# A change to a kernel

A Trainium2 kernel in raw Bass. Each change is traced through the code before it is run; then its result is given, and at the end why.

## The inputs

From the reference program:

~~~python
D_MODEL = 1024
BATCH = 1
SEQ = 512
DEPTH = 2
DEC_BATCH = 8
DEC_SEQ = 1
PAST_LEN = 4096
PAGE_SIZE = 128
N_EVEN = (DEPTH + 1) // 2
N_ODD = DEPTH // 2
CHUNK = 64
CONV_W = 4
EPS = 1e-6
DN_HEADS = 4
DN_DK = 128
DN_DV = 128
DN_QK = DN_HEADS * DN_DK
DN_V = DN_HEADS * DN_DV
DN_CONV_DIM = 2 * DN_QK + DN_V
SSM_HEADS = 8
SSM_P = 64
SSM_INNER = SSM_HEADS * SSM_P
SSM_GROUPS = 2
SSM_N = 128
SSM_CONV_DIM = SSM_INNER + 2 * SSM_GROUPS * SSM_N
MIX_EVEN = DN_V + SSM_INNER
IN_EVEN = DN_CONV_DIM + 2 * DN_HEADS + DN_V + SSM_INNER + SSM_CONV_DIM + SSM_HEADS
GLA_HEADS = 4
GLA_DK = 128
GLA_DV = 256
GLA_K = GLA_HEADS * GLA_DK
GLA_V = GLA_HEADS * GLA_DV
GLA_LR = 16
GLA_NORMALIZER = 16.0
IN_ODD = 2 * GLA_K + 2 * GLA_V + GLA_LR
PEER_HEADS = 8
PEER_DQ = 256
PEER_NKEYS = 128
PEER_TOPK = 16
PEER_N = PEER_NKEYS * PEER_NKEYS
PEER_BLOCK = 256
kernel_name = "hybrid_gdn_ssd_gla_peer_step"
~~~

The reference program's inputs, by name, type and shape:

~~~text
x_prompt: float32 [1, 512, 1024]
x_sample: float32 [8, 1, 1024]
state_dn_conv: float32 [1, 8, 3, 1536]
state_dn: float32 [1, 8, 4, 128, 128]
state_ssm_conv: float32 [1, 8, 3, 1024]
state_ssm: float32 [1, 8, 8, 64, 128]
state_gla: float32 [1, 8, 4, 128, 256]
ln_mix: float32 [2, 1024]
ln_ffn: float32 [2, 1024]
ln_final: float32 [1024]
w_in_even: float32 [1, 1024, 3600]
w_out_even: float32 [1, 1024, 1024]
dn_conv_w: float32 [1, 4, 1536]
dn_a_log: float32 [1, 4]
dn_dt_bias: float32 [1, 4]
dn_norm_w: float32 [1, 128]
ssm_conv_w: float32 [1, 4, 1024]
ssm_conv_b: float32 [1, 1024]
ssm_a_log: float32 [1, 8]
ssm_dt_bias: float32 [1, 8]
ssm_d: float32 [1, 8]
ssm_norm_w: float32 [1, 512]
w_in_odd: float32 [1, 1024, 3088]
gla_w_gate2: float32 [1, 16, 512]
gla_b_gate: float32 [1, 512]
gla_norm_w: float32 [1, 256]
w_out_odd: float32 [1, 1024, 1024]
peer_w_q: float32 [2, 1024, 2048]
peer_keys1: float32 [2, 8, 128, 128]
peer_keys2: float32 [2, 8, 128, 128]
peer_u: float32 [2, 16384, 1024]
peer_v: float32 [2, 16384, 1024]
~~~

## The kernel

This version passes the check below. Parts that the changes do not touch are left out, as marked.

~~~python
import concourse.bass as bass
from concourse import mybir
from contextlib import ExitStack
P = 128
D = 1024
KD = D // P
NP_TOK = 512
NS_TOK = 8
T = 520
EPS = 1e-6
NKEY = 128
TOPK = 16
PH = 8
NEXP = NKEY * NKEY
NPICK = PH * TOPK
RING = 7
SMALL = 8
DIAGS = 4
WSLOTS = 3
STEPS = 138
LEVELS = 7
GC = 32
BIG = 1e30
IDENT, ONES, CAUSAL, STRICT, LEVEL0 = 0, 1, 2, 3, 4
GLAMASK = LEVEL0 + LEVELS
NMASK = GLAMASK + 1
NLOADS = 11
GEMMS = [("even_in", 28), ("even_out", 8), ("query0", 16), ("odd_in", 24), ("odd_out", 8), ("query1", 16)]
BLOCKS = dict(GEMMS)
BASE = {name: sum(b for _, b in GEMMS[:k]) for k, (name, _) in enumerate(GEMMS)}
NBLOCKS = sum(BLOCKS.values())
S = 4
PAIR_AT = (0, 256)
PAIR_N = (256, 264)
MAXN = 264
TILE_AT = (0, 128, 256, 384, 512)
ROWS = (P, P, P, P, NS_TOK)
ORDER = [(name, p) for names in (("even_in", "even_out", "query0"), ("odd_in", "odd_out", "query1"))
         for p in range(2) for name in names]
FIRST_BLOCK = {k: sum(BLOCKS[n] for n, _ in ORDER[:i]) for i, k in enumerate(ORDER)}
UNITS = [(L, t) for L in range(2) for t in (0, 1, S, 2, 3)]
COUNT = [NS_TOK if t == S else NPICK for _, t in UNITS]
FIRST = [sum(COUNT[:u]) for u in range(len(UNITS) + 1)]
HSLOT = (0, 1, 0, 1, 2)
BEFORE = {u: [v for v in range(u) if HSLOT[UNITS[v][1]] == HSLOT[UNITS[u][1]]][-1:] for u in range(len(UNITS))}
END = 1 << 30
EVEN_B, ODD_A, ODD_B = 0, 260, 521
RATE = 6
TOPK_AT = [(-1, 1, -1), (0, 5, 127), (209, 6, 255), (237, 6, 263), (264, 5, 391),
           (423, 3, 519), (521, 5, 647), (723, 6, 775), (751, 6, 783), (785, 3, 911)]
def even_slot(p, off):
    return min(EVEN_B + off, FIRST[2] - 1) if p else -1
def odd_slot(p, off):
    return min(ODD_B + off, FIRST[7] - 1) if p else min(ODD_A + off, FIRST[5] - 1)
def topk_slot(u, off):
    at, _, limit = TOPK_AT[u]
    return -1 if u == 0 else min(at + off, limit)
def step_off(u, i):
    return 5 + i // TOPK_AT[u][1]
def done_off(j):
    return (KD * j + KD - 1) // RATE
E_NORM, E_IN, E_GATE, E_L2, E_SCAN, E_SCAN_LEN = 0, 8, 46, 52, 56, 37
E_SAMPLE, E_MIX, E_OUT, E_QUERY = 130, 162, 169, 186
O_NORM, O_IN, O_GK, O_SCAN, O_SCAN_LEN = 0, 13, 46, 54, 18
O_SAMPLE = 90
O_MIX, O_OUT, O_QUERY = (91, 130), (99, 138), (116, 155)
class Strand:
    def __init__(self, work):
        self.work = work
        self.slot = next(work, END)
    def upto(self, now):
        while self.slot <= now:
            self.slot = next(self.work, END)
def build_program(nc, io):
    f32, u32 = mybir.dt.float32, mybir.dt.uint32
    ALU = mybir.AluOpType
    ACT = mybir.ActivationFunctionType
    X = mybir.AxisListType.X
    with ExitStack() as ctx:
        def sb(name, shape, dt=f32):
            return ctx.enter_context(nc.sbuf_tensor(name, shape, dt))
        sems = {}
        def sem(name):
            if name not in sems:
                sems[name] = ctx.enter_context(nc.semaphore(name))
            return sems[name]
# ... lines 87 to 90 left out
        iota = sb("iota", [P, TOPK])
        oneh = sb("oneh", [P, NS_TOK * NS_TOK])
        eps = sb("eps", [P, 4])
        conv_w = sb("conv_w", [P, 20, 4])
# ... lines 95 to 101 left out
        ps = ctx.enter_context(nc.psum_tensor("ps", [P, 8, 512], f32))
        ident = masks[:, IDENT, :]
        ones = masks[:, ONES, :]
        causal = masks[:, CAUSAL, :]
        def mask4(k):
            return masks[:, k:k + 1, :].to_broadcast([P, 4, P])
        def bank4(bank):
            return ps[:, bank, :].rearrange("p (h i) -> p h i", h=4)
        ring = sb("ring", [P, RING, 2 * D])
        htok = sb("htok", [P, 3, D])
        otok = sb("otok", [P, D])
        diag = sb("diag", [P, DIAGS, P])
        picked = sb("picked", [P, 2, NPICK], u32)
        gates = sb("gates", [P, 2, NPICK])
        ids = sb("ids", [P, 2, NPICK])
        tail_gate = sb("tail_gate", [P, NS_TOK])
        tail_pick = sb("tail_pick", [P, NS_TOK], u32)
        pre = sb("pre", [P, SMALL])
        act_v = sb("act_v", [P, SMALL])
        gated = sb("gated", [P, SMALL])
        hT = sb("hT", [P, KD, MAXN])
        state = sb("state", [P, 1024])
# ... lines 124 to 126 left out
        KEEP = 8912
        keep = sb("keep", [P, KEEP])
        SCRATCH = 11400
        scratch = sb("scratch", [P, SCRATCH])
        class Region:
            def __init__(self, of, size, at=0):
                self.of, self.at, self.end = of, at, size
            def take(self, *shape, dt=f32):
# ... lines 135 to 140 left out
                if dt != f32:
                    v = v.bitcast(dt)
                if len(shape) == 2:
                    v = v.rearrange("p (a b) -> p a b", a=shape[0])
                if len(shape) == 3:
# ... lines 146 to 227 left out
        FINAL = ((0, 256, 7, 792), (256, 128, 9, 916), (384, 136, 10, END - 1))
        def norm_no(k, p):
            return 8 + p if k == 4 else 4 * (k // 2) + 2 * p + k % 2
        def norm_cols(k, p):
            return FINAL[p][0:2] if k == 4 else (PAIR_AT[p], PAIR_N[p])
        def norm_slot(k, p):
            if k == 4:
                return lambda off: FINAL[p][3] + off if p < 2 else END - 1
            if k < 2:
                base = E_NORM if k == 0 else E_OUT
                return lambda off: even_slot(p, base + off)
            base = O_NORM if k == 2 else O_OUT[p]
            return lambda off: odd_slot(p, base + off)
        def square_off(k, c):
            return c if k % 2 == 0 else done_off(c) + 1
        def even_scan(n):
            return lambda off: even_slot(n // 2, E_SCAN + E_SCAN_LEN * (n % 2) + off)
        def odd_scan(n):
            return lambda off: odd_slot(n // 2, O_SCAN + O_SCAN_LEN * (n % 2) + off)
        block = ctx.enter_context(nc.Block())
        @block.sync
        def _(sp):
            n = 0
            for dst, src in ((masks[:, :, :], io["masks"]), (xT[:, :, :], io["xT"]), (ln[:, :, :], io["ln"]),
# ... lines 252 to 255 left out
                             (a_log[:, :], io["a_log"].to_broadcast([P, 12]))):
                sp.dma_start(dst, src).then_inc(sem("params"), 16)
                n += 1
            assert n == NLOADS
# ... lines 260 to 267 left out
        def _(pool):
            LAG = RING
            def even(p):
                def at(off):
                    return even_slot(p, off + LAG)
# ... lines 273 to 280 left out
                for n in (2 * p, 2 * p + 1):
                    slot = even_scan(n)
                    for l in range(1, LEVELS):
                        yield -1 if not p else slot(8 + 2 * (l - 1) + LAG)
                        pool.wait_ge(sem("n_ready"), n + 1)
                        if 6 * n + l > 4:
# ... lines 287 to 309 left out
                def at(off):
                    return odd_slot(p, off + LAG)
# ... lines 312 to 330 left out
                yield at(O_QUERY[p])
                pool.wait_ge(sem("h_ready"), norm_no(3, p) + 1)
                pool.dma_start(keys, io["keys"][1]).then_inc(sem("keys_loaded"), 16)
            def mixers():
                for layer in (even, odd):
                    for p in range(2):
                        yield from layer(p)
                for p in range(3):
                    yield norm_slot(4, p)(20 + LAG)
                    pool.wait_ge(sem("h_ready"), norm_no(4, p) + 1)
                    c0, n = norm_cols(4, p)
                    pool.dma_start(io["o_y"][:, :, c0:c0 + n], y_out[p]).then_inc(sem("y_stored"), 16)
            pool.iota(iota[:, :], pattern=[[1, TOPK]], base=0, channel_multiplier=0,
                      allow_small_or_imprecise_dtypes=True).then_inc(sem("iota_ready"), 1)
            front = Strand(mixers())
            front.upto(-1)
            for u, (L, t) in enumerate(UNITS):
                if t == S:
                    pool.wait_ge(sem("tail_chosen"), L + 1)
                else:
                    pool.wait_ge(sem("chosen"), u + 1)
                for k in range(COUNT[u]):
                    g = FIRST[u] + k
                    index = tail_pick[:, k:k + 1] if t == S else picked[:, HSLOT[t], k:k + 1]
                    if g >= RING:
                        pool.wait_ge(sem("v_done"), g - RING + 1)
                    pool.indirect_dma_start(
                        out=ring[:, g % RING, :], out_offset=None, in_=io["uv"][L],
                        in_offset=bass.IndirectOffsetOnAxis(ap=index, axis=0)).then_inc(sem(f"uv_loaded{g % RING}"), 16)
                    front.upto(g)
            front.upto(END - 1)
            pool.wait_ge(sem("conv_stored"), 32)
            pool.wait_ge(sem("even_stored"), 64)
            pool.wait_ge(sem("gla_stored"), 16)
            pool.wait_ge(sem("gla_chunk_stored0"), 32)
            pool.wait_ge(sem("gla_chunk_stored1"), 32)
            pool.wait_ge(sem("y_stored"), 48)
        @block.tensor
        def _(pe):
            def mm(out, lhsT, rhs, start=True, stop=True):
                return pe.matmul(out, lhsT, rhs, start=start, stop=stop)
            def norm(k, p):
                n = norm_cols(k, p)[1]
                yield norm_slot(k, p)(square_off(k, KD - 1) + 1)
                pe.wait_ge(sem("squares_added"), (norm_no(k, p) + 1) * KD)
                mm(ps[:, 2, 0:n], ones, nacc[:, 0:n]).then_inc(sem("ssq_ready"), 1)
            def gemm(name, p, slot, off, norm):
                n = PAIR_N[p]
                yield slot(p, off)
                pe.wait_ge(sem("h_ready") if norm is not None else sem("mix_ready"),
                           norm_no(norm, p) + 1 if norm is not None else 2 * (name == "odd_out") + p + 1)
                for j in range(BLOCKS[name]):
                    b = FIRST_BLOCK[name, p] + j
# ... lines 384 to 392 left out
            def scan_even(n):
                slot = even_scan(n)
                at = 128 * (n % 2)
                def col(b):
                    return conv[:, b, at:at + P]
# ... lines 398 to 408 left out
                for h in range(4):
                    last = mm(ps[:, 6, h * P:(h + 1) * P], beta[:, n, h:h + 1].to_broadcast([P, P]), ident)
                last.then_inc(sem("rows_ready"), 1)
                yield slot(6)
# ... lines 413 to 422 left out
                for h in range(4):
                    last = pe.transpose(ps[:, 3, h * P:(h + 1) * P], col(4 + h), ident)
                last.then_inc(sem("kk_ready"), 1)
                yield slot(9)
                pe.wait_ge(sem("p0_ready"), n + 1)
                for h in range(4):
                    last = pe.transpose(ps[:, 7, h * P:(h + 1) * P], pmat[:, h, :], ident)
                last.then_inc(sem("x0_ready"), 1)
                yield slot(10)
                for h in range(4):
                    last = pe.transpose(ps[:, 4, h * P:(h + 1) * P], col(8 + h), ident)
                last.then_inc(sem("kk_ready"), 1)
                for l in range(1, LEVELS):
# ... lines 436 to 448 left out
                    if l == 2:
                        for j in range(2):
                            mm(ps[:, 5, j * P:(j + 1) * P], col(16 + j), col(18 + j))
                        for j in range(2):
                            pe.transpose(ps[:, 5, 256 + j * P:256 + (j + 1) * P], col(16 + j), ident)
                    if l == 3:
                        for b in range(4):
                            last = pe.transpose(ps[:, 6, b * P:(b + 1) * P], col(12 + b), ident)
                        last.then_inc(sem("ssm_mm"), 1)
                    if l < LEVELS - 1:
# ... lines 459 to 495 left out
            ROW_BANK = (2, 3, 6, 7)
            def sample_even():
                def slot(off):
                    return even_slot(1, E_SAMPLE + off)
# ... lines 500 to 632 left out
                def slot(off):
                    return odd_slot(1, O_SAMPLE + off)
# ... lines 635 to 659 left out
            def odd(p):
# ... lines 661 to 689 left out
                last.then_inc(sem("sums_ready"), 1)
                yield from gemm("odd_out", p, odd_slot, O_OUT[p], None)
                yield from norm(3, p)
                yield from gemm("query1", p, odd_slot, O_QUERY[p], 3)
            def mixers():
                pe.wait_ge(sem("params"), 16 * NLOADS)
                for layer in (even, odd):
                    for p in range(2):
                        yield from layer(p)
                for p in range(3):
                    yield from norm(4, p)
            def choice():
                for u, (L, t) in enumerate(UNITS):
                    rows, p = ROWS[t], t >= 2
                    at = TILE_AT[t] - PAIR_AT[p]
# ... lines 705 to 710 left out
                    if t == 3:
                        pe.wait_ge(sem("dotted"), FIRST[u - 1])
                    for k in range(2 * PH):
                        if k % 4 == 0:
# ... lines 715 to 719 left out
                    for c in range(KD):
                        last = pe.transpose(ps[0:rows, 4 + c // 4, (c % 4) * P:(c % 4 + 1) * P], hT[:, c, at:at + rows], ident)
                    last.then_inc(sem("htok_mm"), 1)
                    if t == S:
# ... lines 724 to 726 left out
                        for side in range(2):
                            last = pe.transpose(ps[:, 7, side * NS_TOK:(side + 1) * NS_TOK], ids[0:NS_TOK, side, :],
                                                ident[0:NS_TOK, 0:NS_TOK])
                        last.then_inc(sem("tail_mm"), 1)
            def spread(L, b):
                if b >= 2:
                    pe.wait_ge(sem("dotted"), FIRST[5 * L + 2] + b - 1)
                for h in range(2):
                    last = mm(ps[:, 4 + 2 * (b % 2) + h, :], ident[0:NS_TOK, b:b + 1].to_broadcast([NS_TOK, P]),
                              htok[0:NS_TOK, 2, 512 * h:512 * h + 512])
                last.then_inc(sem("spread"), 1)
            front, choose = Strand(mixers()), Strand(choice())
            front.upto(-1)
            choose.upto(-1)
            for u, (L, t) in enumerate(UNITS):
                if t == S:
                    pe.wait_ge(sem("tail_chosen"), L + 1)
                    pe.wait_ge(sem("htok_ready"), u + 2)
                    spread(L, 0)
                    spread(L, 1)
                if u:
                    pe.wait_ge(sem("added"), u)
                for k in range(COUNT[u]):
                    g = FIRST[u] + k
                    pe.wait_ge(sem("weighed"), g + 1)
                    for h in range(2):
                        if t == S:
                            out, weight = ps[0:NS_TOK, h, :], diag[:, g % DIAGS, 0:NS_TOK]
                        else:
                            out, weight = ps[:, h, :], diag[:, g % DIAGS, :]
                        last = mm(out, weight, ring[:, g % RING, D + 512 * h:D + 512 * h + 512], k == 0, k == COUNT[u] - 1)
                    last.then_inc(sem("v_done"), 1)
                    if t == S and k + 2 < NS_TOK:
                        spread(L, k + 2)
                    front.upto(g)
                    choose.upto(g)
                pe.wait_ge(sem("otok_ready"), u + 1)
                rows = ROWS[t]
                for c in range(KD):
                    out = ps[:, 0, c * rows:(c + 1) * rows] if t == S else ps[:, c // 4, (c % 4) * P:(c % 4 + 1) * P]
                    last = pe.transpose(out, otok[0:rows, c * P:(c + 1) * P], ident[0:rows, 0:rows])
                last.then_inc(sem("out_mm"), 1)
            front.upto(END - 1)
        @block.scalar
        def _(act):
            def f(out, in_, func, **k):
                return act.activation(out, in_, func, **k)
            def square(k, p, c):
                c0, n = norm_cols(k, p)
                q = norm_no(k, p)
                if k == 4:
                    act.wait_ge(sem("added"), FINAL[p][2])
                elif k % 2:
                    act.wait_ge(sem("gemm_free"), FIRST_BLOCK[("even_out", "odd_out")[k // 2], p] + c + 1)
                elif k:
                    act.wait_ge(sem("added"), (2, 5)[p])
                if q * KD + c > 1:
                    act.wait_ge(sem("squares_added"), q * KD + c - 1)
                f(nsq[:, c % 2, 0:n], xT[:, c, c0:c0 + n], ACT.Square).then_inc(sem("squares_ready"), 1)
            def root(k, p):
                n = norm_cols(k, p)[1]
                act.wait_ge(sem("ssq_ready"), norm_no(k, p) + 1)
                f(nrt[:, 0:n], ps[:, 2, 0:n], ACT.Sqrt, scale=1.0 / D, bias=eps[:, 0:1]).then_inc(sem("root_ready"), 1)
            def norm(k, p):
                slot = norm_slot(k, p)
                for c in range(KD):
                    yield slot(square_off(k, c))
                    square(k, p, c)
                yield slot(square_off(k, KD - 1) + 2)
                root(k, p)
            def copy(name, p, j, dst):
                b = FIRST_BLOCK[name, p] + j
                act.wait_ge(sem("gemm_done"), b + 1)
                f(dst, ps[:, 2 + b % 2, 0:PAIR_N[p]], ACT.Copy).then_inc(sem("gemm_free"), 1)
            def query_copies(L, p, slot, off):
                for j in range(2 * PH):
                    yield slot(p, off + done_off(j) + 1)
                    if p and j == 0:
                        for name, count in ((("even_stored", 64),), (("gla_chunk_stored0", 32), ("gla_chunk_stored1", 32)))[L]:
                            act.wait_ge(sem(name), count)
                    copy(f"query{L}", p, j, query[:, j, 0:PAIR_N[p]])
            def roots(count, out, in_, scale, e):
                act.wait_ge(sem("sums_ready"), count)
                f(out, in_, ACT.Sqrt, scale=scale, bias=eps[:, e:e + 1]).then_inc(sem("roots_ready"), 1)
            def scan_even(n):
                slot = even_scan(n)
# ... lines 813 to 817 left out
                for l in range(1, LEVELS):
                    yield slot(12 + 3 * (l - 1))
                    act.wait_ge(sem("vt_mm"), 6 * n + l)
                    f(vt, bank4(2), ACT.Copy).then_inc(sem("vt_ready"), 1)
                yield slot(29)
                act.wait_ge(sem("wt_mm"), n + 1)
                f(wt, bank4(7), ACT.Copy, scale=-1.0).then_inc(sem("wt_ready"), 1)
                yield slot(30)
                act.wait_ge(sem("vn_mm"), n + 1)
                f(vn, bank4(2), ACT.Copy).then_inc(sem("vn_ready"), 1)
            def even(p):
                n = PAIR_N[p]
                yield from norm(0, p)
                for j in range(28):
# ... lines 832 to 836 left out
                    else:
                        copy("even_in", p, j, gz[:, j - 20, 0:n])
                    if j % 4 == 1 and 4 < j < 24:
                        i = j // 4 - 1
                        act.wait_ge(sem("conv_done"), 20 * p + 4 * i + 4)
# ... lines 842 to 862 left out
                act.wait_ge(sem("gates_abs"), p + 1)
                f(g_abs[:, r], g_abs[:, r], ACT.Exp, scale=-1.0).then_inc(sem("gates_exp"), 1)
                if p == 0:
                    f(neg_a, a_log[:, :], ACT.Exp)
# ... lines 867 to 888 left out
            def scan_odd(n):
                slot = odd_scan(n)
                yield slot(1)
                act.wait_ge(sem("dm_ready"), n + 1)
                f(e_q, dm, ACT.Exp)
                f(e_k, dm, ACT.Exp, scale=-1.0)
                f(e_b, bt, ACT.Exp)
                f(dl, dl, ACT.Exp).then_inc(sem("exps_ready"), 1)
                yield slot(3)
                act.wait_ge(sem("v_mm"), n + 1)
                f(vtok, ps[:, 3:5, :].rearrange("p b (v i) -> p (b v) i", v=4), ACT.Copy).then_inc(sem("vtok_ready"), 1)
            def odd(p):
                n = PAIR_N[p]
# ... lines 902 to 907 left out
                act.wait_ge(sem("glr_ones"), p + 1)
                f(glrT[0:16, 0:n], ps[0:16, 4, 0:n], ACT.Copy).then_inc(sem("glr_ready"), 1)
                yield odd_slot(p, O_GK + 4)
                act.wait_ge(sem("gk_abs"), p + 1)
                f(gk2, gk2, ACT.Exp, scale=-1.0).then_inc(sem("act_gk"), 1)
                if p:
                    f(sm_a2, sm_a2, ACT.Exp, scale=-1.0).then_inc(sem("act_gk"), 1)
                act.wait_ge(sem("act_gk"), (1, 4)[p])
                f(gk2, gk2, ACT.Ln, bias=eps[:, 2:3]).then_inc(sem("act_gk"), 1)
                if p:
                    f(sm_a2, sm_a2, ACT.Ln, bias=eps[:, 2:3]).then_inc(sem("act_gk"), 1)
                    yield odd_slot(p, O_GK + 5)
                    act.wait_ge(sem("sm_gk"), 1)
                    f(sm_a, sm_a, ACT.Exp, scale=1.0 / 16).then_inc(sem("sm_alpha"), 1)
                for i in range(2):
                    yield from scan_odd(2 * p + i)
# ... lines 924 to 937 left out
            def mixers():
                act.wait_ge(sem("params"), 16 * NLOADS)
                act.wait_ge(sem("eps_ready"), 1)
                for layer in (even, odd):
                    for p in range(2):
                        yield from layer(p)
                for p in range(3):
                    yield from norm(4, p)
            def choice():
                for u, (L, t) in enumerate(UNITS):
                    rows = ROWS[t]
                    yield topk_slot(u, 4)
                    act.wait_ge(sem("score_mm"), u + 1)
                    if u:
                        act.wait_ge(sem("chosen"), u)
                    f(score[0:rows].rearrange("p (b k) i -> p b (k i)", b=4), ps[0:rows, 4:8, :], ACT.Copy)\
                        .then_inc(sem("score_ready"), 1)
                    yield topk_slot(u, 6)
                    act.wait_ge(sem("htok_mm"), u + 1)
                    for v in BEFORE[u]:
                        act.wait_ge(sem("dotted"), FIRST[v + 1])
                    f(htok[0:rows, HSLOT[t], :].rearrange("p (b i) -> p b i", b=2), ps[0:rows, 4:6, :], ACT.Copy)\
                        .then_inc(sem("htok_ready"), 1)
                    yield topk_slot(u, step_off(u, 122))
                    act.wait_ge(sem("best_diff"), u + 1)
                    f(diff[0:rows], diff[0:rows], ACT.Exp).then_inc(sem("best_exp"), 1)
            front, choose = Strand(mixers()), Strand(choice())
            front.upto(-1)
            choose.upto(-1)
            for u, (L, t) in enumerate(UNITS):
                for k in range(COUNT[u]):
                    g = FIRST[u] + k
                    s = g % SMALL
                    act.wait_ge(sem("dotted"), g + 1)
                    f(act_v[:, s:s + 1], pre[:, s:s + 1], ACT.Gelu_apprx_tanh).then_inc(sem("gelu_done"), 1)
                    act.wait_ge(sem("gelu_done"), g + 1)
                    gate = tail_gate[:, k:k + 1] if t == S else gates[:, HSLOT[t], k:k + 1]
                    f(gated[:, s:s + 1], act_v[:, s:s + 1], ACT.Copy, scale=gate).then_inc(sem("gated"), 1)
                    act.wait_ge(sem("gated"), g + 1)
                    if g >= DIAGS:
                        act.wait_ge(sem("v_done"), g - DIAGS + 1)
                    if t == S:
                        dst, src = diag[:, g % DIAGS, 0:NS_TOK], oneh[:, k * NS_TOK:(k + 1) * NS_TOK]
                    else:
                        dst, src = diag[:, g % DIAGS, :], ident
                    f(dst, src, ACT.Copy, scale=gated[:, s:s + 1]).then_inc(sem("weighed"), 1)
                    front.upto(g)
                    choose.upto(g)
                act.wait_ge(sem("v_done"), FIRST[u + 1])
                if u:
                    act.wait_ge(sem("out_mm"), u)
                rows = ROWS[t]
                f(otok[0:rows].rearrange("p (b i) -> p b i", b=2), ps[0:rows, 0:2, :], ACT.Copy).then_inc(sem("otok_ready"), 1)
            front.upto(END - 1)
        @block.vector
        def _(dve):
            tt, stt, tsc, cp = dve.tensor_tensor, dve.scalar_tensor_tensor, dve.tensor_scalar, dve.tensor_copy
            SUB, ADD, MUL = ALU.subtract, ALU.add, ALU.mult
            scale = float(P) ** -0.5
            def signal(name):
                dve.drain()
                dve.sem_inc(sem(name), 1)
            def bc(v, n):
                return v.rearrange("p (k a) -> p k a", a=1).to_broadcast([P, v.shape[1], n])
            def at_end(v):
                return v[:, :, P - 1:P]
            def add_square(k, p, c):
                n = norm_cols(k, p)[1]
                dve.drain()
                dve.wait_ge(sem("squares_ready"), norm_no(k, p) * KD + c + 1)
                if c == 0:
                    cp(nacc[:, 0:n], nsq[:, 0, 0:n]).then_inc(sem("squares_added"), 1)
                else:
                    tt(nacc[:, 0:n], nacc[:, 0:n], nsq[:, c % 2, 0:n], ADD).then_inc(sem("squares_added"), 1)
            def scale_rows(k, p):
                c0, n = norm_cols(k, p)
# ... lines 1014 to 1016 left out
                dve.wait_ge(sem("root_ready"), norm_no(k, p) + 1)
                if k == 0 and p or k == 2:
                    dve.wait_ge(sem("htok_mm"), (2, None, 5, 7)[k + p - (k == 0)] if k else 2)
                dve.reciprocal(nrt[:, 0:n], nrt[:, 0:n])
                dve.drain()
                out = y_out[p] if k == 4 else hT
                for c in range(KD):
                    if c == 4:
                        yield slot(off + 1)
                    last = stt(out[:, c, 0:n], xT[:, c, c0:c0 + n], ln[:, k, c:c + 1], nrt[:, 0:n], MUL, MUL)
                last.then_inc(sem("h_ready"), 1)
            def norm(k, p):
                slot = norm_slot(k, p)
                for c in range(KD):
                    yield slot(square_off(k, c) + 1)
                    add_square(k, p, c)
                yield from scale_rows(k, p)
            def residual(name, p, k):
                c0, n = PAIR_AT[p], PAIR_N[p]
                slot = norm_slot(k, p)
                for j in range(KD):
# ... lines 1038 to 1040 left out
                    x = xT[:, j, c0:c0 + n]
                    tt(x, ps[:, 2 + b % 2, 0:n], x, ADD).then_inc(sem("gemm_free"), 1)
                    if j:
                        add_square(k, p, j - 1)
# ... lines 1045 to 1047 left out
            def conv_block(p, j):
# ... lines 1049 to 1056 left out
                else:
                    cp(hist[:, j, :], x[:, 256:259])
                tsc(y, x[:, 3:259], conv_w[:, j, 3:4], conv_b[:, j:j + 1], MUL, ADD)
                for s in range(1, 4):
                    dve.drain()
                    last = stt(y, x[:, 3 - s:259 - s], conv_w[:, j, 3 - s:4 - s], y, MUL, ADD)
                last.then_inc(sem("conv_done"), 1)
            def conv_sample():
                def wcol(k):
                    return conv_w[:, :, k:k + 1].to_broadcast([P, 20, NS_TOK])
# ... lines 1067 to 1069 left out
                for k in range(3):
                    tt(tmp_c, buf_c[:, k], wcol(k), MUL)
                    dve.drain()
                    tt(acc_c, acc_c, tmp_c, ADD)
                    cp(new_c[:, k], x_new if k == 2 else buf_c[:, k + 1])
                    dve.drain()
                tt(conv[:, :, 256:264], acc_c, conv_b[:, :].rearrange("p (n a) -> p n a", a=1).to_broadcast([P, 20, NS_TOK]), ADD)
                signal("conv_done")
            def l2_scale(p, r):
                n = PAIR_N[p]
                for b in range(0, 4, 2):
                    yield even_slot(p, E_L2 + 2 + 2 * r + b // 2)
                    if b == 0:
                        dve.wait_ge(sem("roots_ready"), 4 * p + r + 1)
                    v = sq8[:, 4 * r + b:4 * r + b + 2, 0:n]
                    dve.reciprocal(v, v)
                    dve.drain()
                    x = conv[:, 4 * r + b:4 * r + b + 2, 0:n]
                    tt(x, x, v, MUL)
                signal("l2_done")
# ... lines 1090 to 1103 left out
            def gates_even_end(p):
                count = 2 + p
                r = slice(2 * p, 2 * p + count)
                dve.wait_ge(sem("gates_act"), p + 1)
                tt(g_sp[:, r], g_sp[:, r], g_abs[:, r], ADD)
                if p == 0:
                    tsc(neg_a, neg_a, -1.0, None, MUL)
                dve.drain()
                tt(g12[:, r], g_sp[:, r, 0:12], neg_a.rearrange("p (a c) -> p a c", a=1).to_broadcast([P, count, 12]), MUL)
                signal("g_ready")
            def scan_even(n):
                slot = even_scan(n)
                at = 128 * (n % 2)
                def cols(a, b):
                    return conv[:, a:b, at:at + P]
# ... lines 1119 to 1124 left out
                dve.drain()
                tsc(dec, dec, 0.0, None, ALU.min).then_inc(sem("dec_ready"), 1)
                tt(kb, cols(4, 8), bank4(6), MUL).then_inc(sem("kb_ready"), 1)
                yield slot(6)
# ... lines 1129 to 1194 left out
            ROW_BANK = (2, 3, 6, 7)
            def sample_even():
                def slot(off):
                    return even_slot(1, E_SAMPLE + off)
                S_ = slice(256, 264)
# ... lines 1200 to 1337 left out
            def chunks(v):
                return v.rearrange("p h (c i) -> p (h c) i", i=GC)
# ... lines 1340 to 1376 left out
            def sample_odd():
                def slot(off):
                    return odd_slot(1, O_SAMPLE + off)
                yield slot(0)
                tsc(sm_q, oproj[:, 0:4, 256:264], scale, None, MUL).then_inc(sem("sm_q_ready"), 1)
                dve.wait_ge(sem("sm_alpha"), 1)
                for q in range(4):
# ... lines 1384 to 1403 left out
            def mix_odd(p):
                n = PAIR_N[p]
                signal("mixed")
                for b in range(0, 4, 2):
# ... lines 1408 to 1411 left out
                    for k in range(2 * b, 2 * b + 4):
                        stt(hT[:, k, 0:n], hT[:, k, 0:n], head_w[:, 9 + k % 2:10 + k % 2], o_r[:, k // 2, 0:n], MUL, MUL)
                yield odd_slot(p, O_MIX[p] + 5)
                dve.wait_ge(sem("gz_ready"), 3 + p)
# ... lines 1416 to 1418 left out
            def odd(p):
                yield from norm(2, p)
                dve.memset(glrT[0:17, :], 1.0)
                signal("glr_ones")
                yield from gates_odd(p)
                for i in range(2):
                    yield from scan_odd(2 * p + i)
                if p:
                    yield from sample_odd()
                yield from mix_odd(p)
                yield from residual("odd_out", p, 3)
            def mixers():
                for c, v in enumerate((EPS, P * EPS, 1.0)):
                    dve.memset(eps[:, c:c + 1], v)
                dve.memset(g_raw, 0.0)
                dve.memset(oneh[:, :], 0.0)
                dve.drain()
                dve.memset(oneh[:, 0:NS_TOK * NS_TOK:NS_TOK + 1], 1.0)
                signal("eps_ready")
                dve.wait_ge(sem("params"), 16 * NLOADS)
# ... lines 1439 to 1443 left out
            def topk_step(u, i):
                L, t = UNITS[u]
                rows = ROWS[t]
                R = slice(0, rows)
                if i == 0:
                    dve.wait_ge(sem("score_ready"), u + 1)
                if i < 80:
                    part, k = divmod(i, 16)
                    src, vals, idx = score[R, k, :], topv[R, k, :], topi[R, k, :]
                elif 82 <= i < 122:
                    part, k = divmod(i - 82, 8)
                    src, vals, idx = cand[R, k, :], bests[R, k, :], bestj[R, k, :]
                else:
                    part, k = None, 0
                if k == 0:
                    dve.drain()
                if part == 0:
                    dve.max(vals[:, 0:8], src)
                elif part == 1:
                    dve.max_index(idx[:, 0:8], vals[:, 0:8], src)
                elif part == 2:
                    dve.match_replace(out=src, in_to_replace=vals[:, 0:8], in_values=src, imm_value=-3e38)
                elif part == 3:
                    dve.max(vals[:, 8:16], src)
                elif part == 4:
                    dve.max_index(idx[:, 8:16], vals[:, 8:16], src)
                elif i == 80:
                    cp(topf[R], topi[R])
                elif i == 81:
                    v = topv[R].rearrange("p (h s) a -> p h s a", s=2)
                    tt(cand[R].rearrange("p h (a b) -> p h a b", a=TOPK),
                       v[:, :, 0, :].rearrange("p h (a b) -> p h a b", b=1).to_broadcast([rows, PH, TOPK, TOPK]),
                       v[:, :, 1:2, :].to_broadcast([rows, PH, TOPK, TOPK]), ADD)
                elif i == 122:
                    tt(diff[R], bests[R], bests[R, :, 0:1].to_broadcast([rows, PH, TOPK]), SUB)\
                        .then_inc(sem("best_diff"), 1)
                elif i < 133:
                    side, j = divmod(i - 123, 5)
                    op, by = ((ALU.logical_shift_right, 4), (ALU.bitwise_and, 15))[side]
                    e4 = eq[R].rearrange("p h (k a) -> p h k a", a=TOPK)
                    if j == 0:
                        tsc(posu[R], bestj[R], by, None, op)
                    elif j == 1:
                        cp(posf[R], posu[R])
                    elif j == 2:
                        tt(eq[R].rearrange("p h (k a) -> p (h k) a", a=TOPK),
                           posf[R].rearrange("p h (k a) -> p (h k) a", a=1).to_broadcast([rows, NPICK, TOPK]),
                           iota[R].rearrange("p (k a) -> p k a", k=1).to_broadcast([rows, NPICK, TOPK]), ALU.is_equal)
                    elif j == 3:
                        of = topf[R].rearrange("p (h s) a -> p h s a", s=2)[:, :, side:side + 1, :]
                        tt(e4, e4, of.to_broadcast([rows, PH, TOPK, TOPK]), MUL)
                    else:
                        dve.reduce_sum(ids[R, side, :], eq[R].rearrange("p h (k a) -> p (h k) a", a=TOPK), axis=X)
                elif i == 133:
                    dst = ids[R, 0, :] if t == S else picked[R, HSLOT[t], :]
                    stt(dst, ids[R, 0, :], float(NKEY), ids[R, 1, :], MUL, ADD)
                elif i == 134:
                    dve.wait_ge(sem("best_exp"), u + 1)
                    dve.reduce_sum(ssum[R], diff[R], axis=X)
                elif i == 135:
                    dve.reciprocal(ssum[R], ssum[R])
                elif i == 136:
                    for v in BEFORE[u]:
                        if t != S:
                            dve.wait_ge(sem("weighed"), FIRST[v + 1])
                    dst = ids[R, 1, :] if t == S else gates[R, HSLOT[t], :]
                    tt(dst.rearrange("p (h k) -> p h k", h=PH), diff[R],
                       ssum[R].rearrange("p (h a) -> p h a", a=1).to_broadcast([rows, PH, TOPK]), MUL)
                elif i == 137:
                    dve.sem_inc(sem("chosen"), 1)
            def choice():
                for u, (L, t) in enumerate(UNITS):
                    if u == 0:
                        dve.wait_ge(sem("iota_ready"), 1)
                    for i in range(STEPS):
                        yield topk_slot(u, step_off(u, i))
                        topk_step(u, i)
                    if t == S:
                        yield topk_slot(u, step_off(u, STEPS - 1) + 1)
                        dve.wait_ge(sem("tail_mm"), L + 1)
                        for v in BEFORE[u]:
                            dve.wait_ge(sem("weighed"), FIRST[v + 1])
                        cp(tail_pick[:, :], ps[:, 7, 0:NS_TOK])
                        cp(tail_gate[:, :], ps[:, 7, NS_TOK:2 * NS_TOK])
                        signal("tail_chosen")
            def add_out(u):
                dve.wait_ge(sem("out_mm"), u + 1)
                t = UNITS[u][1]
                x = xT[:, :, TILE_AT[t]:TILE_AT[t] + ROWS[t]]
                if t == S:
                    y = ps[:, 0, 0:KD * NS_TOK].rearrange("p (c b) -> p c b", c=KD)
                else:
                    y = ps[:, 0:2, :].rearrange("p b (c i) -> p (b c) i", c=4)
                tt(x, x, y, ADD).then_inc(sem("added"), 1)
            front, choose = Strand(mixers()), Strand(choice())
            front.upto(-1)
            choose.upto(-1)
            for u, (L, t) in enumerate(UNITS):
                if t != S:
                    dve.wait_ge(sem("htok_ready"), u + 1)
                for k in range(COUNT[u]):
                    g = FIRST[u] + k
                    if t == S:
                        dve.wait_ge(sem("spread"), L * NS_TOK + k + 1)
                        h = ps[:, 4 + 2 * (k % 2):6 + 2 * (k % 2), :]
                    else:
                        h = htok[:, HSLOT[t], :]
                    dve.wait_ge(sem(f"uv_loaded{g % RING}"), 16 * (g // RING + 1))
                    x = ring[:, g % RING, 0:D]
                    if t == S:
                        x = x.rearrange("p (b i) -> p b i", b=2)
                    stt(x, x, 1.0, h, MUL, MUL, accum_out=pre[:, g % SMALL:g % SMALL + 1]).then_inc(sem("dotted"), 1)
                    if k == 1 and u:
                        add_out(u - 1)
                    front.upto(g)
                    choose.upto(g)
            add_out(len(UNITS) - 1)
            front.upto(END - 1)
INPUTS = dict(
    masks=(P, NMASK, P), xT=(P, KD, T), ln=(P, 5, KD), conv_w=(P, 20, 4), conv_b=(P, 20), small_w=(P, KD, 16),
    glr_w=(P, KD, 16), head_w=(P, 16), gate2=(17, 512), small_b=(1, 16), a_log=(1, 12),
    conv_buf=(P, 3, 20, NS_TOK), s_dn=(P, 32 * P), s_ssm=(P, NS_TOK * 512), s_gla=(P, 32 * 256),
    keys0=(P, 16, NKEY), keys1=(P, 16, NKEY), weights=(NBLOCKS, P, D),
    uv0=(NEXP, 2 * D), uv1=(NEXP, 2 * D))
OUTPUTS = dict(
    o_y=(P, KD, T), o_conv_p=(P, 3, 20), o_conv_s=(P, 3, 20, NS_TOK), o_dn=(P, 9, 512), o_ssm=(P, 9, 512),
    o_gla=(P, 9, 1024))
def constant_masks():
    import numpy as np
    r, c = np.arange(P)[:, None], np.arange(P)[None, :]
    m = [r == c, r == r + 0 * c, c >= r, c > r]
    for l in range(LEVELS):
        s = 1 << l
        m.append((r // (2 * s) == c // (2 * s)) & (r // s < c // s))
    m.append((r // GC == c // GC) & (c >= r))
    return np.ascontiguousarray(np.stack(m, axis=1).astype(np.float32))
def kernel(**inp):
# ... lines 1581 to 1583 left out
    A = {k: np.asarray(v) for k, v in inp.items()}
    f = np.ascontiguousarray
    def rows(w):
        return w.reshape(KD, P, -1).transpose(1, 0, 2)
    def blocks(w):
        return w.reshape(KD, P, -1, P).transpose(2, 1, 0, 3).reshape(-1, P, D)
    def cols(v):
        return v.reshape(-1, P).T
# ... lines 1592 to 1599 left out
    ins = dict(
# ... lines 1601 to 1611 left out
        gate2=np.concatenate([A["gla_w_gate2"][0], A["gla_b_gate"]], axis=0),
        small_b=np.concatenate([A["dn_dt_bias"][0], A["ssm_dt_bias"][0], zero(4, np.float32)])[None],
        a_log=np.concatenate([A["dn_a_log"][0], A["ssm_a_log"][0]])[None],
        conv_buf=conv_buf.reshape(NS_TOK, 3, 20, P).transpose(3, 1, 2, 0),
        s_dn=A["state_dn"][0].transpose(2, 0, 1, 3).reshape(P, -1),
# ... lines 1617 to 1628 left out
    io = {k: nc.dram_tensor("in_" + k, s, f32, kind="ExternalInput").ap() for k, s in INPUTS.items()}
    for k, s in INPUTS.items():
        assert ins[k].shape == s and ins[k].dtype == np.float32, (k, ins[k].shape, s)
    io.update({k: nc.dram_tensor("out_" + k, s, f32, kind="ExternalOutput").ap() for k, s in OUTPUTS.items()})
    for k in ("keys", "uv"):
# ... lines 1634 to 1638 left out
    new = r["out_o_conv_s"].transpose(3, 1, 2, 0).reshape(1, NS_TOK, 3, 2560)
    dn = r["out_o_dn"].reshape(P, 9, 4, P).transpose(1, 2, 0, 3)[None]
    ssm = r["out_o_ssm"].reshape(P, 9, 8, 64).transpose(1, 2, 3, 0)[None]
    gla = r["out_o_gla"].reshape(P, 9, 4, 256).transpose(1, 2, 0, 3)[None]
    return (f(y[None, :NP_TOK]), f(y[NP_TOK:, None]), f(tail[..., :1536]), f(dn[:, :1]), f(tail[..., 1536:]),
            f(ssm[:, :1]), f(gla[:, :1]), f(new[..., :1536]), f(dn[:, 1:]), f(new[..., 1536:]), f(ssm[:, 1:]),
            f(gla[:, 1:]))
~~~

## The check

Each version is built for the chip and then run in the instruction-level simulator with its race detector on. The run must end, and the outputs must be finite and agree with the reference within bounds. A version can fail by a data race, a semaphore race, a deadlock, NaN or inf, wrong values, a read of memory that it has not written, or a refusal by the build. The simulator fills memory that was never written with NaN and refuses most reads of bytes that still belong to an earlier tile.

## Change 1, to the kernel above

~~~diff
--- before.py
+++ after.py
@@ -41,6 +41,10 @@
 UNITS = [(L, t) for L in range(2) for t in (0, 1, S, 2, 3)]
 COUNT = [NS_TOK if t == S else NPICK for _, t in UNITS]
 FIRST = [sum(COUNT[:u]) for u in range(len(UNITS) + 1)]
+ASIDE = [t != S and u < 8 and k % 4 == 2 for u, (_, t) in enumerate(UNITS) for k in range(COUNT[u])]
+SUMMED = [sum(ASIDE[:g]) for g in range(len(ASIDE) + 1)]
+TURNED = [g - n for g, n in enumerate(SUMMED)]
+HAS_ASIDE = [any(ASIDE[FIRST[u]:FIRST[u + 1]]) for u in range(len(UNITS))]
 HSLOT = (0, 1, 0, 1, 2)
 BEFORE = {u: [v for v in range(u) if HSLOT[UNITS[v][1]] == HSLOT[UNITS[u][1]]][-1:] for u in range(len(UNITS))}
 END = 1 << 30
@@ -352,8 +356,10 @@
                 for k in range(COUNT[u]):
                     g = FIRST[u] + k
                     index = tail_pick[:, k:k + 1] if t == S else picked[:, HSLOT[t], k:k + 1]
-                    if g >= RING:
-                        pool.wait_ge(sem("v_done"), g - RING + 1)
+                    if g >= RING and ASIDE[g - RING]:
+                        pool.wait_ge(sem("side_done"), SUMMED[g - RING + 1])
+                    elif g >= RING:
+                        pool.wait_ge(sem("v_done"), TURNED[g - RING + 1])
                     pool.indirect_dma_start(
                         out=ring[:, g % RING, :], out_offset=None, in_=io["uv"][L],
                         in_offset=bass.IndirectOffsetOnAxis(ap=index, axis=0)).then_inc(sem(f"uv_loaded{g % RING}"), 16)
@@ -748,14 +754,16 @@
                     pe.wait_ge(sem("added"), u)
                 for k in range(COUNT[u]):
                     g = FIRST[u] + k
-                    pe.wait_ge(sem("weighed"), g + 1)
-                    for h in range(2):
-                        if t == S:
-                            out, weight = ps[0:NS_TOK, h, :], diag[:, g % DIAGS, 0:NS_TOK]
-                        else:
-                            out, weight = ps[:, h, :], diag[:, g % DIAGS, :]
-                        last = mm(out, weight, ring[:, g % RING, D + 512 * h:D + 512 * h + 512], k == 0, k == COUNT[u] - 1)
-                    last.then_inc(sem("v_done"), 1)
+                    if not ASIDE[g]:
+                        pe.wait_ge(sem("weighed"), TURNED[g + 1])
+                        d = TURNED[g] % DIAGS
+                        for h in range(2):
+                            if t == S:
+                                out, weight = ps[0:NS_TOK, h, :], diag[:, d, 0:NS_TOK]
+                            else:
+                                out, weight = ps[:, h, :], diag[:, d, :]
+                            last = mm(out, weight, ring[:, g % RING, D + 512 * h:D + 512 * h + 512], k == 0, k == COUNT[u] - 1)
+                        last.then_inc(sem("v_done"), 1)
                     if t == S and k + 2 < NS_TOK:
                         spread(L, k + 2)
                     front.upto(g)
@@ -973,17 +981,21 @@
                     act.wait_ge(sem("gelu_done"), g + 1)
                     gate = tail_gate[:, k:k + 1] if t == S else gates[:, HSLOT[t], k:k + 1]
                     f(gated[:, s:s + 1], act_v[:, s:s + 1], ACT.Copy, scale=gate).then_inc(sem("gated"), 1)
-                    act.wait_ge(sem("gated"), g + 1)
-                    if g >= DIAGS:
-                        act.wait_ge(sem("v_done"), g - DIAGS + 1)
-                    if t == S:
-                        dst, src = diag[:, g % DIAGS, 0:NS_TOK], oneh[:, k * NS_TOK:(k + 1) * NS_TOK]
-                    else:
-                        dst, src = diag[:, g % DIAGS, :], ident
-                    f(dst, src, ACT.Copy, scale=gated[:, s:s + 1]).then_inc(sem("weighed"), 1)
+                    if not ASIDE[g]:
+                        act.wait_ge(sem("gated"), g + 1)
+                        d = TURNED[g]
+                        if d >= DIAGS:
+                            act.wait_ge(sem("v_done"), d - DIAGS + 1)
+                        if t == S:
+                            dst, src = diag[:, d % DIAGS, 0:NS_TOK], oneh[:, k * NS_TOK:(k + 1) * NS_TOK]
+                        else:
+                            dst, src = diag[:, d % DIAGS, :], ident
+                        f(dst, src, ACT.Copy, scale=gated[:, s:s + 1]).then_inc(sem("weighed"), 1)
                     front.upto(g)
                     choose.upto(g)
-                act.wait_ge(sem("v_done"), FIRST[u + 1])
+                if HAS_ASIDE[u]:
+                    continue
+                act.wait_ge(sem("v_done"), TURNED[FIRST[u + 1]])
                 if u:
                     act.wait_ge(sem("out_mm"), u)
                 rows = ROWS[t]
@@ -1505,7 +1517,7 @@
                 elif i == 136:
                     for v in BEFORE[u]:
                         if t != S:
-                            dve.wait_ge(sem("weighed"), FIRST[v + 1])
+                            dve.wait_ge(sem("gated"), FIRST[v + 1])
                     dst = ids[R, 1, :] if t == S else gates[R, HSLOT[t], :]
                     tt(dst.rearrange("p (h k) -> p h k", h=PH), diff[R],
                        ssum[R].rearrange("p (h a) -> p h a", a=1).to_broadcast([rows, PH, TOPK]), MUL)
@@ -1522,10 +1534,26 @@
                         yield topk_slot(u, step_off(u, STEPS - 1) + 1)
                         dve.wait_ge(sem("tail_mm"), L + 1)
                         for v in BEFORE[u]:
-                            dve.wait_ge(sem("weighed"), FIRST[v + 1])
+                            dve.wait_ge(sem("gated"), FIRST[v + 1])
                         cp(tail_pick[:, :], ps[:, 7, 0:NS_TOK])
                         cp(tail_gate[:, :], ps[:, 7, NS_TOK:2 * NS_TOK])
                         signal("tail_chosen")
+            def add_v(g):
+                u = [v for v in range(len(UNITS)) if FIRST[v] <= g][-1]
+                weight = gated[:, g % SMALL:g % SMALL + 1]
+                dve.wait_ge(sem("gated"), g + 1)
+                if SUMMED[g] == SUMMED[FIRST[u]]:
+                    if u:
+                        dve.wait_ge(sem("out_mm"), u)
+                    last = tsc(otok[:, :], ring[:, g % RING, D:2 * D], weight, None, MUL)
+                else:
+                    last = stt(otok[:, :], ring[:, g % RING, D:2 * D], weight, otok[:, :], MUL, ADD)
+                last.then_inc(sem("side_done"), 1)
+            def join_out(u):
+                dve.wait_ge(sem("v_done"), TURNED[FIRST[u + 1]])
+                dve.wait_ge(sem("side_done"), SUMMED[FIRST[u + 1]])
+                x = otok.rearrange("p (b i) -> p b i", b=2)
+                tt(x, x, ps[:, 0:2, :], ADD).then_inc(sem("otok_ready"), 1)
             def add_out(u):
                 dve.wait_ge(sem("out_mm"), u + 1)
                 t = UNITS[u][1]
@@ -1553,6 +1581,10 @@
                     if t == S:
                         x = x.rearrange("p (b i) -> p b i", b=2)
                     stt(x, x, 1.0, h, MUL, MUL, accum_out=pre[:, g % SMALL:g % SMALL + 1]).then_inc(sem("dotted"), 1)
+                    if g >= 2 and ASIDE[g - 2]:
+                        add_v(g - 2)
+                    if k == 0 and u and HAS_ASIDE[u - 1]:
+                        join_out(u - 1)
                     if k == 1 and u:
                         add_out(u - 1)
                     front.upto(g)
~~~

### Trace

**1. Hunks in order.**
- Tables: `ASIDE` picks k % 4 == 2 in units 0, 1, 3, 4, 5, 6. `SUMMED` and `TURNED` count both kinds of pick, and `HAS_ASIDE` is per unit.
- Pool: the reuse wait on `ring` becomes `side_done` or `v_done` with new counts.
- PE: aside picks skip the matmuls into banks 0 and 1. The `diag` slot becomes `TURNED[g] % DIAGS`.
- ACT: aside picks skip the `diag` write, and aside units `continue` past the `otok` copy and its `otok_ready`.
- DVE choice: the waits on `weighed` before `gates` and `tail_gate` become waits on `gated`.
- DVE: new `add_v` (`ring`, `gated`, `otok`, `side_done`) and `join_out` (`otok`, banks 0 and 1, `otok_ready`).
- DVE loop: `add_v(g - 2)` follows the dot, and `join_out(u - 1)` runs at k == 0.

**2. Counts.** `FIRST` = 0, 128, 256, 264, 392, 520, 648, 776, 784, 912, 1040. Unit 0 has asides 2, 6, ..., 126, which is 32 picks, so `SUMMED[128]` = 32 and `TURNED[128]` = 96. Picks k = 0 and k = 127 are never aside, so the start and stop flags both reach a real matmul. At g = 3, `TURNED[3]` = 2, so PE reads diag slot 2 after `weighed` >= 3. ACT wrote slot 2 as its third `weighed`, so the two sides agree.

**3. Is a ring slot freed too early?** For g = 9, g - 7 = 2 is aside, and the wait is `side_done` >= `SUMMED[3]` = 1, which `add_v(2)` gives in DVE iteration 4. For g = 128, g - 7 = 121, and the wait is `v_done` >= `TURNED[122]` = 92. Thirty asides lie at or below 118, so the ninety-second turned pick is 121 itself. `add_v` waits `gated` >= g + 1, which follows `dotted` for the same pick, so the in-place dot on that slot is also over. The slot is covered.

**4. `diag` reuse.** At d = 4 ACT waits `v_done` >= 1, the matmul that read slot 0. Since `v_done` now counts turned picks only, this matches.

**5. Can `gated` be overwritten while `add_v` reads it?** `add_v(2)` is issued in iteration 4. ACT rewrites slot 2 at g = 10, after `dotted` >= 11. That dot sits behind `add_v(2)` on DVE, whose queue the Trainium skill's PSUM page calls strict FIFO. The ring wait adds to it: the dot of g = 10 is behind `uv_loaded3` for g = 10. Pool issues its loads in order, so that load comes after Pool's wait at g = 9 for `side_done` >= 1. The read is over by then.

**6. Is `otok` carried safely between `add_v` calls?** `add_v(6)` runs in iteration 8 after the dots of 5, 6, 7 and 8. Could it read a stale `otok` from `add_v(2)`? The Vector engine page warns that same-engine read-after-write is unsafe with nothing between, and says that an intervening DVE op removes it. Here four dots intervene, and `add_v(6)` also waits `gated` >= 7, which needs the dot of pick 6, issued after `add_v(2)`. `join_out` waits the full `side_done` explicitly, which covers `add_v(126)` issued directly before it.

**7. Operands.** `tsc` and `stt` take a [P, 1] fp32 scalar and SBUF tensors starting at partition 0. `join_out` has one PSUM input and one SBUF input, within the one-PSUM-input rule. `otok` is first written by `tsc`, because `SUMMED[g] == SUMMED[FIRST[u]]` holds at k = 2. No unwritten bytes are read.

**8. Waits moved to `gated`.** `gates` and `tail_gate` are read by the ACT op that increments `gated`, so waiting on it protects the actual read. `FIRST[v + 1]` counts every pick, as `gated` still does.

**9. Boundary 0 to 1.** PE ends unit 0 at `pe.wait_ge(sem("otok_ready"), 1)`. ACT continues without signalling. DVE in unit 1 waits `htok_ready` >= 2; the printed choice slots for unit 1 end by 127. It then waits `uv_loaded2` for g = 128, which Pool can load by step 3. After that dot, `add_v(126)` needs `gated` >= 127, then `join_out(0)` needs `v_done` >= 96 and `side_done` >= 32. All can arrive, `otok_ready` becomes 1, and PE proceeds. `add_out(0)` at k = 1 waits `out_mm` >= 1. This boundary works.

**10. Boundary 1 to 2, where t == S.** Does DVE reach `join_out(1)`? Its iteration k = 0 of unit 2 begins with `dve.wait_ge(sem("spread"), L * NS_TOK + k + 1)`, that is `spread` >= 1. `join_out(1)` stands after that wait and after the dot.

Who raises `spread`? Only `last.then_inc(sem("spread"), 1)` inside `spread(L, b)`. Its first call is `spread(L, 0)` at the head of PE's unit 2. Before that, PE must finish unit 1, whose tail holds `pe.wait_ge(sem("otok_ready"), u + 1)`, that is `otok_ready` >= 2.

**11. Can another source raise `otok_ready` to 2?** ACT's copy is skipped in units 0 and 1, since `if HAS_ASIDE[u]: continue` holds. ACT's next copy would be at the end of unit 2, behind `dotted` >= 257, which is the very dot DVE has not issued. `join_out(0)` gave 1. So PE waits for `join_out(1)`, DVE stands before it at `spread` >= 1, and PE alone can raise `spread`. The circle closes with no dependence on timing.

**12. Does an interleaved strand break the circle?** `front.upto` and `choose.upto` run after the DVE wait, and PE's calls for g = 255 precede its `otok_ready` wait. Neither can run while both queues are blocked. Parts of `choice` and the mixers are left out and are not guessed at; the two main loops, the definition of `spread` and its calls there are printed.

**13. Remaining places.** Boundary 6 to 7 has the same shape with `spread` >= 9. Boundary 4 to 5 resembles 0 to 1. Units 8 and 9 have no asides, and ACT still copies.

**14. Weighing.** The checked accesses in units 0 and 1 are ordered, and no earlier refusal or race shows in the printed lines. The certain fault is the cross-wait of PE and DVE entering unit 2, met on every schedule after the dot of g = 255. The forecast is a deadlock.

Verdict before the run: it deadlocks (chance of passing: 3 in 100).

### Result

The version deadlocked.

~~~text
DeadlockException: Deadlock detected!
simulate(): machine quiescent with 23 timeline(s) still parked — deadlock:
  Core 0: ACT waits for DVE, DVE waits for PE, PE waits for ACT.
  Core 0: ACT is stuck at I-13387 (Activation, kernel.py:781): dotted (Sem191) i
~~~

## Trying a fix

Steps 10 and 11 found it: DVE waits for PE on `spread`, PE on `otok_ready`, ACT on `dotted` (Sem191) at line 781, its `return act.activation`. PE is likely charged to ACT for ACT's later copies. The line is cut. `join_out` must precede both `spread` waits, units 2 and 7.

~~~diff
--- before.py
+++ after.py
@@ -1573,4 +1573,7 @@
                     g = FIRST[u] + k
                     if t == S:
+                        if k == 0 and HAS_ASIDE[u - 1]:
+                            add_v(g - 2)
+                            join_out(u - 1)
                         dve.wait_ge(sem("spread"), L * NS_TOK + k + 1)
                         h = ps[:, 4 + 2 * (k % 2):6 + 2 * (k % 2), :]
@@ -1582,7 +1585,7 @@
                         x = x.rearrange("p (b i) -> p b i", b=2)
                     stt(x, x, 1.0, h, MUL, MUL, accum_out=pre[:, g % SMALL:g % SMALL + 1]).then_inc(sem("dotted"), 1)
-                    if g >= 2 and ASIDE[g - 2]:
+                    if t != S and g >= 2 and ASIDE[g - 2]:
                         add_v(g - 2)
-                    if k == 0 and u and HAS_ASIDE[u - 1]:
+                    if k == 0 and t != S and u and HAS_ASIDE[u - 1]:
                         join_out(u - 1)
                     if k == 1 and u:
~~~

Before unit 2, `add_v(254)` brings `side_done` to 64 and `join_out(1)` brings `otok_ready` to 2, with no need of `spread` or the dot of 256; unit 7 follows the same pattern. The new conditions run each aside once. ACT's third `otok_ready` still follows `out_mm` >= 2. The remaining risk is a left-out wait that still counts every pick on `weighed` or `v_done`, or a race in the later units that the deadlock hid. Chance of passing: 86 in 100.

The patched version passed the check.

The run confirms that the patch cures the cross-wait at the entries of units 2 and 7; the patched version was not run on a chip. No hunk was tested alone. Before these two units DVE now waits for `gated`, `v_done` and `side_done` ahead of the first dot, where the change placed the join behind it. That `join_out` must move is stricter than the circle requires: the circle would also open if PE's first `spread` calls came ahead of its `otok_ready` wait. That order was not tried.

## Why change 1 failed

The deciding rule comes from the code: each engine meets its waits in program order, so an increment that stands behind a wait cannot help to meet it. In the first kernel ACT copied `otok` after `v_done` and needed nothing from DVE's unit-2 dots. A chip would hang too; the Trainium skill's page on debugging hangs lists unsatisfiable semaphore waits as a cause.

The trace in hindsight. The forecast was right, and for the right cause: steps 10 and 11 hold and decide the case. The patched version's pass clears, for the simulator only, the new `ring`, `gated`, `otok` and `diag` accesses of steps 3 to 8. The other boundary of the same shape named in step 13, 6 to 7, was not reached in the failing run; the patched version passes it, because the repair covers both `t == S` units. Step 12 left hidden strand code unguessed, and the verdict did not rest on it.

To carry over. When a unit's closing signal moves from one engine to another engine's next-unit loop, check at every unit boundary, special units included, that no wait ahead of the new increment depends, directly or through other engines, on an increment that stands behind a wait for it. A wait on what the waiting engine raised earlier, such as `side_done` in `join_out`, is harmless.
